# A change to a kernel

A Trainium2 kernel in raw Bass. Each change is traced through the code before it is run; then its result is given, and at the end why.

## The inputs

From the reference program:

~~~python
D_MODEL = 1024
BATCH = 1
SEQ = 512
DEPTH = 1
HEAD_DIM = 64
ATTN_WIDTH = D_MODEL // 2
N_ATTN_HEADS = ATTN_WIDTH // HEAD_DIM
N_KV_HEADS = 2
KV_WIDTH = N_KV_HEADS * HEAD_DIM
WINDOW = 128
BLOCK = 128
ROPE_THETA = 500000.0
ROTARY_DIM = HEAD_DIM // 4
POOL_WINDOWS = (2, 4, 8, 16)
N_POOL_GROUPS = len(POOL_WINDOWS)
POOL_WIDTH = D_MODEL // 2
POOL_GROUP_WIDTH = POOL_WIDTH // N_POOL_GROUPS
MIX_WIDTH = ATTN_WIDTH + POOL_WIDTH
IN_WIDTH = ATTN_WIDTH + 2 * KV_WIDTH + POOL_WIDTH
D_FF = 2816
EPS = 1e-6
DEPTH_2 = 2
CHUNK = 64
ROPE_THETA_2 = 10000.0
A_Q_HEADS = (D_MODEL // 2) // HEAD_DIM
A_KV_HEADS = A_Q_HEADS // 4
A_WINDOW = 128
A_PREV_CHUNKS = A_WINDOW // CHUNK
B_KEY_DIM = 128
B_VAL_DIM = 128
B_HEADS = (D_MODEL // 2) // B_VAL_DIM
B_BLOCK = 32
C_HEADS = D_MODEL // HEAD_DIM
C_PREV_CHUNKS = 8
REL_CLIP = 128
CONV_WIDTH = 3
A_Q_DIM = A_Q_HEADS * HEAD_DIM
A_KV_DIM = A_KV_HEADS * HEAD_DIM
B_QK_DIM = B_HEADS * B_KEY_DIM
B_V_DIM = B_HEADS * B_VAL_DIM
def setup_inputs(seed=0):
    out = dict(first_inputs(seed))
    for name, value in second_inputs(seed + 1).items():
        if name != "x":
            out[name + "_2"] = value
    return out
def setup_inputs(seed=0):
    import zlib
    import numpy as np
    out = dict(_drawn_inputs(seed))
    spreads = {}
    factors = {'sink_logits': 64.0, 'even_sinks_2': 64.0, 'hgrn_norm_w_2': 7.749, 'ffn_conv_b_2': 3.335}
    for name, (base, spread) in spreads.items():
        noise = np.random.default_rng([zlib.crc32(name.encode()), seed]).standard_normal(out[name].shape)
        drawn = base * np.exp(spread * noise) if base else spread * noise
        out[name] = jnp.asarray(drawn.astype(out[name].dtype))
    for name, factor in factors.items():
        out[name] = (out[name] * factor).astype(out[name].dtype)
    return out
~~~

## The kernel

This version passes the check below. Parts that the changes do not touch are left out, as marked.

~~~python
import concourse.bass as bass
import numpy as np
from concourse import mybir
from contextlib import ExitStack
F32 = mybir.dt.float32
F32R = mybir.dt.float32r
U32 = mybir.dt.uint32
ALU = mybir.AluOpType
ACT = mybir.ActivationFunctionType
P = 128
T = 512
D = 1024
KD = D // P
F = 2816
KF = F // P
NB = T // P
# ... lines 17 to 19 left out
PAIR = 2 * KD * P
# ... lines 21 to 36 left out
NVEC = _c
# ... lines 38 to 50 stand in the diff
PAIR_TILES = []
for _s in STAGES:
    _s.q0, _s.g0 = _q, _g
# ... lines 54 to 57 left out
BY = {s.name: s for s in STAGES}
for _n, _x, _r in (("up1", 0, 0), ("in1", 1, 1), ("up2", 2, 2), ("in2", 3, 4), ("up3", 4, 6), ("in3", 5, 8), ("up4", 6, 10)):
    BY[_n].x_index, BY[_n].stat = _x, _r
# ... lines 61 to 63 left out
    BY[_n].x_index, BY[_n].stat, BY[_n].next_norm, BY[_n].factor = _x, _r, (COL[_v] if _v else None), _f
NW = COL["norm_w_2"]
BARRIERS = {
    "down2": dict(kind="final", col=COL["final_norm"], next_col=NW + 0 * KD, x_index=3, stat=4, h0=0),
    "out2": dict(kind="post", col=NW + 1 * KD, next_col=NW + 2 * KD, x_index=4, stat=6, h0=8),
    "down3": dict(kind="post", col=NW + 3 * KD, next_col=NW + 4 * KD, x_index=5, stat=8, h0=16),
    "out3": dict(kind="post", col=NW + 5 * KD, next_col=NW + 6 * KD, x_index=6, stat=10, h0=24),
# ... lines 71 to 80 stand in the diff
    for _h in range(_a["heads"]):
        for _n in range(NB):
# ... lines 83 to 88 left out
def chunk(t, m, width=T):
    if isinstance(m, int):
        return t[:, m * width:(m + 1) * width]
    return t[:, bass.ds(m * width, width)]
def column(t, c):
    return t[:, c:c + 1] if isinstance(c, int) else t[:, bass.ds(c, 1)]
def repeat(eng, n, body, first=0, last=0):
    first = min(first, n)
    last = min(last, n - first)
# ... lines 98 to 107 left out
def build(nc, x_t, vecs, weights, mixer_consts, pool_tab, small_consts, pool_w, sinks, rel_bias, out_t, scratch, skew, stop=None):
    names = [s.name for s in STAGES]
    stages = STAGES if stop is None else STAGES[:names.index(stop) + 1]
    last_pair = stages[-1].q0 + stages[-1].pairs
# ... lines 112 to 118 stand in the diff
            t = at(name, [P, words], dt, place[0])
            place[0] += (words * 4 + 31) // 32 * 32
            return t
        def sem(name):
            return ctx.enter_context(nc.semaphore(name))
        act_at = place[0]
        act = new("act", 2 * KF * T, F32R)
        x_at = place[0]
        x_split = new("x_split", 2 * KD * T, F32R)
        h = new("h", KD * T)
        raw = new("raw", 2 * PAIR)
        w_hi = new("w_hi", 2 * PAIR, F32R)
        w_lo = new("w_lo", 2 * PAIR, F32R)
# ... lines 132 to 137 left out
        ssum = new("ssum", T)
        rstd = new("rstd", T)
# ... lines 140 to 143 left out
        arena_words = (place[0] - base + 3) // 4
# ... lines 145 to 151 stand in the diff
        mask = mconst[:, 2 * T:2 * T + 384]
        perm = mconst[:, 2 * T + 384:3 * T]
        pick = [mconst[:, 3 * T + g * P:3 * T + (g + 1) * P] for g in range(2)]
# ... lines 155 to 170 stand in the diff
        csum = up_at("csum", T + 1 + 2 * PAD, 19)
        pool_e = up_at("pool_e", T + 1, 21)
        hf, hq, hg, hv = (proj[:, k * T:(k + 4) * T] for k in (0, 4, 8, 12))
        he, hk, hc = up_at("he", 4 * T, 28), up_at("hk", 4 * T, 32), up_at("hc", 4 * T, 40)
# ... lines 175 to 185 stand in the diff
        hi_rounded = sem("hi_rounded")
        lo_rounded = sem("lo_rounded")
        pair_done = sem("pair_done")
        evacuated = sem("evacuated")
# ... lines 190 to 198 left out
        x_ready = sem("x_ready")
# ... lines 200 to 205 left out
        rstd_ready = sem("rstd_ready")
# ... lines 207 to 213 left out
        const_landed = sem("const_landed")
        tab_landed = sem("tab_landed")
        sink_landed = sem("sink_landed")
        rope_ps = sem("rope_ps")
        rope_done = sem("rope_done")
        kdup_done = sem("kdup_done")
        v_ps = sem("v_ps")
        v_done = sem("v_done")
        scores_ps = sem("scores_ps")
        neg_max = sem("neg_max")
# ... lines 224 to 227 left out
        weighed = sem("weighed")
        far_ready = sem("far_ready")
        csum_done = sem("csum_done")
        csum_used = sem("csum_used")
# ... lines 232 to 237 stand in the diff
        hg_sig = sem("hg_sig")
# ... lines 239 to 261 left out
        NEG, ROW, INV = (tiny[:, 16 * k:16 * (k + 1)] for k in range(3))
# ... lines 263 to 318 stand in the diff
                u = step - LAG_T
                if 0 <= u < len(units):
                    nk = units[u][4]
                    pe.wait_ge(probs_normed, u0 + u + 1)
# ... lines 323 to 329 stand in the diff
                    c, hh, n, lo, nk = units[u]
# ... lines 331 to 350 stand in the diff
                for g in range(4):
                    pe.wait_ge(pool_diff, g + 1)
                    pe.matmul(bank(4 + g), pw[:, g * P:(g + 1) * P], pool_d[g][:, :], start=True, stop=True).then_inc(pool_ps, 1)
# ... lines 354 to 365 stand in the diff
                    eng.wait_ge(probs_t_ps, u0 + u + 1)
                    if u >= 2:
                        eng.wait_ge(weighed, u0 + u - 1)
                    w = units[u][4] * P
                    eng.activation(prob_t[:, (u % 2) * T:(u % 2) * T + w], bank(3 + u % 2)[:, 0:w], ACT.Copy).then_inc(probs_t, 1)
# ... lines 371 to 389 stand in the diff
                    eng.activation(chunk(mix_hi, 4 + g), bank(4 + g), ACT.Copy, scale=column(vec, COL["pool_scale"] + g))\
                        .then_inc(mix_hi_ready, 1)
        def attention_dve(eng, a, link):
            at_, units = ATTENTIONS[a], ATTENTIONS[a]["units"]
            u0, nc_ = at_["u0"], at_["heads"] // 2
            eng.wait_ge(evacuated, projected(a))
            eng.wait_ge(const_landed, 16 * (a + 1))
# ... lines 397 to 401 left out
            def rotated(out, plain, turned, done, count):
                link(eng.tensor_tensor(rot_a[:, :], plain, cos, ALU.mult))
                link(eng.tensor_tensor(rot_b[:, :], turned, sin, ALU.mult))
                eng.tensor_tensor(out, rot_a[:, :], rot_b[:, :], ALU.add).then_inc(done, 1)
                eng.wait_ge(done, count)
            def rotate(c):
                eng.wait_ge(rope_ps, 6 * a + 2 + c + 1)
                rotated(chunk(proj, at_["q"] + c), chunk(proj, at_["q"] + c), bank(7), rope_done, 4 * a + c + 1)
            def window_sums(g):
                if g:
                    eng.wait_ge(csum_used, g)
# ... lines 413 to 423 stand in the diff
                    c, hh, n, lo, nk = units[u]
# ... lines 425 to 431 stand in the diff
                    k = stat_col(c, hh, n)
# ... lines 433 to 446 stand in the diff
                    eng.wait_ge(mix_hi_ready, KD * a + c + 1)
# ... lines 448 to 454 stand in the diff
            if a == 0:
                for g in range(4):
                    eng.wait_ge(mix_hi_ready, 4 + g + 1)
                    eng.scalar_tensor_tensor(chunk(mix_lo, 4 + g), bank(4 + g), column(vec, COL["pool_scale"] + g),
                                             chunk(mix_hi, 4 + g).bitcast(F32), ALU.mult, ALU.subtract).then_inc(mix_ready, 1)
        def pool_gpsimd(eng):
            for g, w in enumerate(POOL_WINDOWS):
# ... lines 462 to 467 left out
                eng.tensor_tensor(pool_e[:, :], pool_e[:, :], ptab[:, g * TAIL:g * TAIL + T + 1], ALU.mult).then_inc(pool_step, 1)
                eng.wait_ge(pool_step, 2 * g + 1)
                eng.tensor_tensor(pool_d[g][:, :], pool_e[:, 0:T], pool_e[:, 1:T + 1], ALU.add).then_inc(pool_step, 1)
                eng.wait_ge(pool_step, 2 * g + 2)
                eng.tensor_tensor(pool_d[g][:, :], pool_d[g][:, :], chunk(proj, 6 + g), ALU.subtract).then_inc(pool_diff, 1)
        def skewed(hd):
# ... lines 474 to 492 stand in the diff
            for hd in range(4):
                for n in range(NB):
                    ins = pe.transpose(bank(4 + hd)[:, n * P:(n + 1) * P], src[:, hd * T + n * P:hd * T + (n + 1) * P], ident)
                ins.then_inc(hg_tp, 1)
        def hgrn_pe(pe):
            pe.wait_ge(mix_ready, KD + 4)
            pe.wait_ge(hg_q, 3)
            def mean_square(hd):
                pe.wait_ge(hg_osq, hd + 1)
                for n in range(NB):
                    ins = pe.matmul(bank(7)[:, n:n + 1], osq[:, n * P:(n + 1) * P], mean_head[:, 0:1], start=True, stop=True)
# ... lines 504 to 571 left out
            def split(hd):
                eng.wait_ge(hg_norm, hd + 1)
                eng.activation(chunk(mix_hi, 4 + hd), up[:, :], ACT.Copy).then_inc(mix_hi_ready, 1)
# ... lines 575 to 719 left out
        def _(pe):
# ... lines 721 to 725 left out
            def mean_squares(r):
                pe.wait_ge(vec_landed, 32)
                pe.wait_ge(ssum_ready, KD * (r + 1))
                for n in range(NB):
                    ins = pe.matmul(bank(STATS_BANK)[:, n:n + 1], ssum[:, n * P:(n + 1) * P], mean_d[:, 0:1], start=True, stop=True)
                ins.then_inc(ms_ready, 1)
            def spread_roots(r):
                pe.wait_ge(diag_ready, r + 1)
                pe.matmul(bank(STATS_BANK), mean_d, rstd[:, :], start=True, stop=True).then_inc(spread, 1)
            def product(b, hi, lo, rhs_hi, rhs_lo, start, stop):
                pe.matmul(bank(b), hi, rhs_hi, start=start, stop=False)
                pe.matmul(bank(b), hi, rhs_lo, start=False, stop=False)
# ... lines 738 to 752 stand in the diff
                    stats_at = 2 if st.name in ("up1", "in1", "up2") else 4
                    def body(i, u=2, st=st, r_hi=r_hi, r_lo=r_lo, ready=ready, mixed=mixed, stats_at=stats_at):
                        for s in range(u):
                            slot, pair_bank = (st.q0 + s) % 2, (st.g0 + s) % 2
                            wait(pe, lo_rounded, st.q0 + s + 1 + 2 * i)
                            wait(pe, evacuated, st.g0 + s - 1 + 2 * i)
# ... lines 759 to 811 left out
        def round_weights(eng, q, i, per):
            slot = q % 2
            wait(eng, raw_landed[slot], 16 * (q // 2 + 1) + 8 * per * i)
            wait(eng, pair_done, q - 1 + per * i)
            n = PAIR_TILES[q] * P
            w = slice(slot * PAIR, slot * PAIR + n)
            eng.activation(w_hi[:, w], raw[:, w], ACT.Copy).then_inc(hi_rounded, 1)
        def rest_weights(eng, q, i, per):
            slot = q % 2
            wait(eng, hi_rounded, q + 1 + per * i)
            n = PAIR_TILES[q] * P
            w = slice(slot * PAIR, slot * PAIR + n)
            eng.tensor_tensor(w_lo[:, w], raw[:, w], w_hi[:, w].bitcast(F32), ALU.subtract).then_inc(lo_rounded, 1)
        def square(eng, r, m, src, parity):
            wait_act(eng, ssum_ready, KD * r + m - 1)
            eng.activation(chunk(sq, parity), src, ACT.Square).then_inc(sq_ready, 1)
        def add_square(eng, r, m, parity):
            wait(eng, sq_ready, KD * r + m + 1)
            wait(eng, ssum_ready, KD * r + m)
            eng.tensor_tensor(ssum[:, :], ssum[:, :], chunk(sq, parity), ALU.add).then_inc(ssum_ready, 1)
# ... lines 832 to 847 left out
        def _(eng):
            def root(r):
                wait(eng, ms_ready, r + 1)
                eng.activation(std4, bank(STATS_BANK)[:, 0:NB], ACT.Sqrt, bias=lbs[:, 31:32]).then_inc(std_ready, 1)
# ... lines 852 to 861 left out
            for st in stages:
                if st.name == "out1":
                    attention_act(eng, 0)
# ... lines 865 to 872 stand in the diff
                f0 = KF * ("up1", "up2", "up3", "up4").index(st.name) if st.name.startswith("up") else 0
# ... lines 874 to 884 left out
                def pair_step(i, s, per, st=st, f0=f0):
# ... lines 886 to 905 left out
# ... lines 906 to 912 stand in the diff
# ... lines 913 to 933 left out
        def _(eng):
            steps = [0]
            def link(ins):
                steps[0] += 1
                ins.then_inc(dve_step, 1)
                eng.wait_ge(dve_step, steps[0])
            def inverse(r):
                wait(eng, std_ready, r + 1)
                link(eng.reciprocal(inv4, std4))
                eng.scalar_tensor_tensor(rstd[:, :].rearrange("p (n t) -> p n t", t=P), ident[:, None, :].to_broadcast([P, NB, P]),
                                         float(D), inv4[:, :, None].to_broadcast([P, NB, P]), ALU.mult, ALU.mult)\
                    .then_inc(diag_ready, 1)
                wait(eng, spread, r + 1)
# ... lines 947 to 953 left out
            for st in stages:
                if st.name == "out1":
                    attention_dve(eng, 0, link)
# ... lines 957 to 964 stand in the diff
                    eng.tensor_copy(rstd[:, :], bank(STATS_BANK)).then_inc(rstd_ready, 1)
                    eng.wait_ge(rstd_ready, ("up1", "in1", "up2", "in2", "up3", "in3", "up4").index(st.name) + 1)
# ... lines 967 to 982 left out
                def pair_step(i, s, per, st=st, f0=f0, conv0=conv0, layer=layer):
# ... lines 984 to 1016 left out
                    elif st.kind == "in" or s % 2:
                        wait_act(eng, pair_done, done)
                        ms = [2 * s + 4 * i, 2 * s + 1 + 4 * i] if st.kind == "in" else [s // 2 + 2 * i]
                        for k, m in enumerate(ms):
                            if st.evac == "add":
                                ins = eng.scalar_tensor_tensor(chunk(h, m), bank(b + k), st.factor, chunk(h, m), ALU.mult, ALU.add)
                            else:
                                ins = eng.tensor_copy(chunk(y, m), bank(b + k))
# ... lines 1025 to 1031 left out
                    if st.evac in ("silu", "conv"):
# ... lines 1033 to 1039 stand in the diff
                            if st.name == "in2":
# ... lines 1041 to 1070 left out
        def _(eng):
# ... lines 1072 to 1078 left out
            eng.wait_ge(table_landed, 48)
# ... lines 1080 to 1096 stand in the diff
                        wait(eng, scaled_ready, bar["h0"] - 8 + m + 1)
                        eng.tensor_tensor(chunk(h, m), chunk(h, m), (gate, gated)[m % 2][:, :], ALU.add).then_inc(h_ready, 1)
            if stop is not None:
                eng.wait_ge(evacuated, stages[-1].g0 + stages[-1].groups)
# ... lines 1101 to 1109 left out
def lay_out(inputs):
# ... lines 1111 to 1114 left out
    def tiles(w):
        k, m = w.shape
# ... lines 1117 to 1122 stand in the diff
    w["up1"] = twin(a["ffn1_w_gate"][0], a["ffn1_w_up"][0])
# ... lines 1124 to 1128 left out
    w["in2"] = pairs(tiles(a["even_w_in_2"][0])[IN2_ORDER])
# ... lines 1130 to 1137 stand in the diff
    arrays["pool_w"] = a["pool_w"][0].transpose(1, 0, 2).reshape(P, 4 * P)
# ... lines 1139 to 1204 left out
~~~

## The check

Each version is built for the chip and then run in the instruction-level simulator with its race detector on. The run must end, and the outputs must be finite and agree with the reference within bounds. A version can fail by a data race, a semaphore race, a deadlock, NaN or inf, wrong values, a read of memory that it has not written, or a refusal by the build. The simulator fills memory that was never written with NaN and refuses most reads of bytes that still belong to an earlier tile.

## Change 1, to the kernel above

~~~diff
--- before.py
+++ after.py
@@ -38,13 +38,14 @@
 class Stage:
     def __init__(self, name, kind, pairs, groups, evac):
         self.name, self.kind, self.pairs, self.groups, self.evac = name, kind, pairs, groups, evac
+        self.woven = evac in ("stream", "split")
 STAGES = [
     Stage("up1", "in", KF, KF, "silu"), Stage("down1", "down", 2 * KD, KD, "add"),
     Stage("in1", "in", 5, 5, "project"), Stage("out1", "in", KD // 2, KD // 2, "add"),
     Stage("up2", "in", KF, KF, "silu"), Stage("down2", "down", 2 * KD, KD, "add"),
     Stage("in2", "in", 11, 11, "project"), Stage("out2", "in", KD // 2, KD // 2, "hold"),
     Stage("up3", "in", KF, KF, "conv"), Stage("down3", "down", 2 * KD, KD, "hold"),
-    Stage("in3", "in", 12, 12, "project"), Stage("out3", "in", KD // 2, KD // 2, "hold"),
+    Stage("in3", "in", 12, 24, "stream"), Stage("out3", "in", KD // 2, 2 * KD, "split"),
     Stage("up4", "in", KF, KF, "conv"), Stage("down4", "down", 2 * KD, KD, "hold"),
 ]
 _q = _g = 0
@@ -71,10 +72,13 @@
     "down4": dict(kind="post", col=NW + 7 * KD, next_col=None, x_index=None, stat=None, h0=32),
 }
 IN2_ORDER = [*range(10, 14), *range(6, 10), *range(18, 22), *range(14, 18), *range(0, 6)]
+IN3_ORDER = [t for c in range(KD) for t in (c, KD + c, 2 * KD + c)]
+FIRST = 6
+SLOT = 6
+SLOTS_BEFORE = 4
 ATTENTIONS = [
     dict(heads=8, grouped=True, back=1, ahead=1, q=0, k=4, v=5),
     dict(heads=8, grouped=True, back=1, ahead=0, q=16, k=20, v=21),
-    dict(heads=16, grouped=False, back=NB, ahead=0, q=0, k=8, v=16),
 ]
 for _i, _a in enumerate(ATTENTIONS):
     _a["units"] = []
@@ -112,7 +116,7 @@
     with ExitStack() as ctx:
         base = nc.sbuf_base
         place = [(base + 31) // 32 * 32]
-        SLOT = T * 4
+        ROOM = T * 4
         def at(name, shape, dt, offset):
             return nc.alloc_sbuf_tensor_at(name, shape, dt, offset=offset)
         def new(name, words, dt=F32):
@@ -145,7 +149,7 @@
         ctx.enter_context(nc.sbuf_tensor("arena", [P, arena_words], F32))
         ident, mean_d, mean_head = small[:, 0:P], small[:, P:2 * P], small[:, 2 * P:3 * P]
         proj = at("proj", [P, 24 * T], F32, act_at)
-        mconst = at("mconst", [P, 4 * T], F32, act_at + 24 * SLOT)
+        mconst = at("mconst", [P, 4 * T], F32, act_at + 24 * ROOM)
         mix_hi = act[:, 28 * T:36 * T]
         mix_lo = act[:, 36 * T:44 * T]
         cos, sin = mconst[:, 0:T], mconst[:, T:2 * T]
@@ -155,16 +159,16 @@
         pick_perm = [mconst[:, 3 * T + (2 + g) * P:3 * T + (3 + g) * P] for g in range(2)]
         squares = at("squares", [P, KD * T], F32, act_at)
         y = at("y", [P, KD * T], F32, x_at)
-        xs = lambda n, words, k: at(n, [P, words], F32, x_at + k * SLOT)
+        xs = lambda n, words, k: at(n, [P, words], F32, x_at + k * ROOM)
         rot_a, rot_b = xs("rot_a", T, 0), xs("rot_b", T, 1)
         kdup = xs("kdup", 2 * T, 2)
         v_tok = xs("v_tok", 2 * T, 4)
         spare = [xs(f"spare{k}", T, k) for k in (0, 1, 14, 15)]
         near = [xs(f"near{k}", T, k) for k in range(6, 12)]
-        score = [near[:2] + [spare[s]] for s in (2, 2, 0)]
-        prob = [near[2:] + [spare[s]] for s in (3, 3, 1)]
+        score = near[:2] + [spare[2]]
+        prob = near[2:] + [spare[3]]
         prob_t = xs("prob_t", 2 * T, 12)
-        up_at = lambda n, words, k: at(n, [P, words], F32, act_at + k * SLOT)
+        up_at = lambda n, words, k: at(n, [P, words], F32, act_at + k * ROOM)
         pw = up_at("pw", 4 * P, 11)
         pool_d = [up_at(f"pool_d{g}", T, k) for g, k in enumerate((10, 12, 13, 23))]
         ptab = up_at("ptab", 4 * TAIL, 14)
@@ -175,11 +179,17 @@
         state = [xs("state0", 4 * T, 8), xs("state1", 4 * T, 12)]
         s_t = up_at("s_t", 2 * T, 20)
         osq = up_at("osq", T, 22)
-        biases = [up_at("bias0", T, 35), up_at("bias1", T, 43)]
         reset = up_at("reset", T, 23)
+        ring = up_at("ring", 9 * T, 0)
+        weigh = up_at("weigh", 4 * T, 9)
+        turned = up_at("turned", 4 * T, 13)
+        v_turned = up_at("v_turned", 2 * T, 17)
+        biases = up_at("biases", 4 * T, 19)
+        mask3 = up_at("mask3", P, 23)
         ps = ctx.enter_context(nc.psum_tensor("ps", [P, 8 * T], F32))
         bank = lambda b, n=1: ps[:, b * T:(b + n) * T]
         STATS_BANK, WARM_BANK = 4, 7
+        OUT_BANK, V_BANK, SCORE_BANK, TURN_BANK = 1, 3, 4, 6
         raw_landed = [sem(f"raw_landed{k}") for k in range(2)]
         x_landed = [sem(f"x_landed{k}") for k in range(X_LOADS)]
         vec_landed = sem("vec_landed")
@@ -232,6 +242,18 @@
         pool_diff = sem("pool_diff")
         pool_ps = sem("pool_ps")
         bias_landed = [sem(f"bias_landed{k}") for k in range(2)]
+        part_done = sem("part_done")
+        w_v_ps = sem("w_v_ps")
+        w_v_done = sem("w_v_done")
+        w_scores = sem("w_scores")
+        w_max = sem("w_max")
+        w_probs = sem("w_probs")
+        w_normed = sem("w_normed")
+        w_turned = sem("w_turned")
+        w_copied = sem("w_copied")
+        w_weighed = sem("w_weighed")
+        w_mix_hi = sem("w_mix_hi")
+        w_mix = sem("w_mix")
         bias_scaled = sem("bias_scaled")
         bias_ready = sem("bias_ready")
         table_landed = sem("table_landed")
@@ -263,56 +285,46 @@
         std4, inv4 = tiny[:, 112:116], tiny[:, 116:120]
         sink_col, neg_sink, decay = tiny[:, 80:96], tiny[:, 96:112], tiny[:, 128:192]
         lb_m, lb_e, lb_s, lb, lb_rest = (tiny[:, 192 + 8 * k:200 + 8 * k] for k in range(5))
-        IN = ("in1", "in2", "in3")
-        LAG_N, LAG_T, LAG_V, LAG_MIX, AHEAD = 2, 4, 5, 6, (3, 3, 9)
+        IN = ("in1", "in2")
+        LAG_N, LAG_T, LAG_V, LAG_MIX, AHEAD = 2, 4, 5, 6, (3, 3)
         def projected(a):
             s = BY[IN[a]]
             return s.g0 + s.groups
         def stat_col(c, hh, n):
             k = 8 * (c % 2) + 4 * hh + n
             return slice(k, k + 1)
-        def key_bias(a, c, hh, n, lo, nk):
-            if a < 2:
-                off = (lo - (n - 1)) * P
-                return mask[:, off:off + nk * P]
-            off = (NB - 1 - n) * P
-            return biases[hh][:, off:off + nk * P]
+        def key_bias(n, lo, nk):
+            off = (lo - (n - 1)) * P
+            return mask[:, off:off + nk * P]
         def attention_pe(pe, a):
             at_, units = ATTENTIONS[a], ATTENTIONS[a]["units"]
             u0, nc_ = at_["u0"], at_["heads"] // 2
             pe.wait_ge(evacuated, projected(a))
             pe.wait_ge(const_landed, 16 * (a + 1))
-            def values(c):
-                b = 3 if a < 2 else 7
-                src = at_["v"] + (c if a == 2 else 0)
+            def values():
+                src = at_["v"]
                 for n in range(NB):
-                    ins = pe.transpose(bank(b)[:, n * P:(n + 1) * P], proj[:, src * T + n * P:src * T + (n + 1) * P], ident)
+                    ins = pe.transpose(bank(3)[:, n * P:(n + 1) * P], proj[:, src * T + n * P:src * T + (n + 1) * P], ident)
                 ins.then_inc(v_ps, 1)
             def rotate(c):
                 pe.matmul(bank(7), perm, chunk(proj, at_["q"] + c), start=True, stop=True).then_inc(rope_ps, 1)
-            if a < 2:
-                for g in range(2):
-                    pe.matmul(bank(7 - 2 * g), pick[g], chunk(proj, at_["k"]), start=True, stop=True)
-                    pe.matmul(bank(6 - 2 * g), pick_perm[g], chunk(proj, at_["k"]), start=True, stop=True).then_inc(rope_ps, 1)
-                values(0)
-                pe.wait_ge(kdup_done, 2 * a + 1)
-                rotate(0)
-                pe.wait_ge(v_done, a + 1)
-            else:
-                values(0)
+            for g in range(2):
+                pe.matmul(bank(7 - 2 * g), pick[g], chunk(proj, at_["k"]), start=True, stop=True)
+                pe.matmul(bank(6 - 2 * g), pick_perm[g], chunk(proj, at_["k"]), start=True, stop=True).then_inc(rope_ps, 1)
+            values()
+            pe.wait_ge(kdup_done, 2 * a + 1)
+            rotate(0)
+            pe.wait_ge(v_done, a + 1)
             for step in range(len(units) + LAG_MIX + 1):
                 if step < len(units):
                     c, hh, n, lo, nk = units[step]
-                    if hh == 0 and n == 0 and a < 2:
+                    if hh == 0 and n == 0:
                         pe.wait_ge(rope_done, 4 * a + c + 1)
                         pe.wait_ge(kdup_done, 2 * a + 2)
                     if step >= 3:
                         pe.wait_ge(neg_max, u0 + step - 2)
                     rows = slice(64 * hh, 64 * hh + 64)
-                    if a < 2:
-                        k_ap = kdup[rows, (c // 2) * T + lo * P:(c // 2) * T + (lo + nk) * P]
-                    else:
-                        k_ap = proj[rows, (at_["k"] + c) * T + lo * P:(at_["k"] + c) * T + (lo + nk) * P]
+                    k_ap = kdup[rows, (c // 2) * T + lo * P:(c // 2) * T + (lo + nk) * P]
                     qs = (at_["q"] + c) * T + n * P
                     pe.matmul(bank(step % 3)[:, 0:nk * P], proj[rows, qs:qs + P], k_ap, start=True, stop=True)\
                         .then_inc(scores_ps, 1)
@@ -323,7 +335,7 @@
                     if u >= 2:
                         pe.wait_ge(probs_t, u0 + u - 1)
                     for j in range(nk):
-                        ins = pe.transpose(bank(3 + u % 2)[:, j * P:(j + 1) * P], prob[a][u % 5][:, j * P:(j + 1) * P], ident)
+                        ins = pe.transpose(bank(3 + u % 2)[:, j * P:(j + 1) * P], prob[u % 5][:, j * P:(j + 1) * P], ident)
                     ins.then_inc(probs_t_ps, 1)
                 u = step - LAG_V
                 if 0 <= u < len(units):
@@ -331,20 +343,15 @@
                     if hh == 0 and n == 0:
                         if c >= 2:
                             pe.wait_ge(mix_ready, KD * a + c - 1)
-                        if a == 2:
-                            pe.wait_ge(v_done, 2 + c + 1)
                     pe.wait_ge(probs_t, u0 + u + 1)
                     for j in range(nk):
-                        vc = (lo + j) * P + (64 * (c // 2) if a < 2 else (c % 2) * T + 64 * hh)
+                        vc = (lo + j) * P + 64 * (c // 2)
                         ins = pe.matmul(bank(5 + c % 2)[64 * hh:64 * hh + 64, n * P:(n + 1) * P], v_tok[:, vc:vc + 64],
                                         prob_t[:, (u % 2) * T + j * P:(u % 2) * T + (j + 1) * P], start=j == 0, stop=j == nk - 1)
                     ins.then_inc(weighed, 1)
                 c, e = divmod(step - AHEAD[a], 8)
                 if e == 0 and 0 <= c < nc_ - 1:
-                    if a < 2:
-                        rotate(c + 1)
-                    else:
-                        values(c + 1)
+                    rotate(c + 1)
             if a == 0:
                 pe.wait_ge(mix_ready, nc_)
                 pe.wait_ge(tab_landed, 32)
@@ -354,12 +361,8 @@
         def attention_act(eng, a):
             at_, units = ATTENTIONS[a], ATTENTIONS[a]["units"]
             u0, nc_ = at_["u0"], at_["heads"] // 2
-            def values(c):
-                eng.wait_ge(v_ps, (a if a < 2 else 2 + c) + 1)
-                if a == 2 and c >= 2:
-                    eng.wait_ge(weighed, u0 + 8 * (c - 1))
-                eng.activation(chunk(v_tok, c % 2 if a == 2 else 0), bank(7 if a == 2 else 3), ACT.Copy).then_inc(v_done, 1)
-            values(0)
+            eng.wait_ge(v_ps, a + 1)
+            eng.activation(chunk(v_tok, 0), bank(3), ACT.Copy).then_inc(v_done, 1)
             for step in range(len(units) + LAG_MIX + 1):
                 u = step - LAG_T
                 if 0 <= u < len(units):
@@ -371,19 +374,16 @@
                 if step < len(units):
                     c, hh, n, lo, nk = units[step]
                     k = stat_col(c, hh, n)
-                    w = nk * P + (a < 2)
+                    w = nk * P + 1
                     eng.wait_ge(neg_max, u0 + step + 1)
                     if step >= 5:
                         eng.wait_ge(probs_t_ps, u0 + step - 4)
-                    eng.activation(prob[a][step % 5][:, 0:w], score[a][step % 3][:, 0:w],
+                    eng.activation(prob[step % 5][:, 0:w], score[step % 3][:, 0:w],
                                    ACT.Exp, bias=NEG[:, k], scale=-1.0, accum_out=ROW[:, k]).then_inc(probs, 1)
                 c, e = divmod(step - 7 - LAG_MIX, 8)
                 if e == 0 and 0 <= c < nc_:
                     eng.wait_ge(weighed, u0 + 8 * c + 8)
                     eng.activation(chunk(mix_hi, c), bank(5 + c % 2), ACT.Copy).then_inc(mix_hi_ready, 1)
-                c, e = divmod(step - AHEAD[a], 8)
-                if e == 0 and 0 <= c < nc_ - 1 and a == 2:
-                    values(c + 1)
             if a == 0:
                 for g in range(4):
                     eng.wait_ge(pool_ps, g + 1)
@@ -413,11 +413,10 @@
                 u = chunk(proj, 6 + g)
                 link(eng.tensor_tensor_scan(csum[:, PAD + 1:PAD + 1 + T], gate[:, :], u, 0.0, ALU.mult, ALU.add))
                 eng.tensor_copy(csum[:, PAD + 1 + T:], csum[:, PAD + T:PAD + T + 1].to_broadcast([P, PAD])).then_inc(csum_done, 1)
-            if a < 2:
-                for g in range(2):
-                    eng.wait_ge(rope_ps, 6 * a + g + 1)
-                    rotated(chunk(kdup, g), bank(7 - 2 * g), bank(6 - 2 * g), kdup_done, 2 * a + g + 1)
-                rotate(0)
+            for g in range(2):
+                eng.wait_ge(rope_ps, 6 * a + g + 1)
+                rotated(chunk(kdup, g), bank(7 - 2 * g), bank(6 - 2 * g), kdup_done, 2 * a + g + 1)
+            rotate(0)
             for step in range(len(units) + LAG_MIX + 1):
                 u = step - LAG_N
                 if 0 <= u < len(units):
@@ -425,7 +424,7 @@
                     k = stat_col(c, hh, n)
                     eng.wait_ge(probs, u0 + u + 1)
                     link(eng.reciprocal(INV[:, k], ROW[:, k]))
-                    p = prob[a][u % 5][:, 0:nk * P]
+                    p = prob[u % 5][:, 0:nk * P]
                     eng.tensor_scalar(p, p, INV[:, k], None, ALU.mult).then_inc(probs_normed, 1)
                 if step < len(units):
                     c, hh, n, lo, nk = units[step]
@@ -433,14 +432,11 @@
                     eng.wait_ge(scores_ps, u0 + step + 1)
                     if step >= 3:
                         eng.wait_ge(probs, u0 + step - 2)
-                    if a == 2 and n == 0:
-                        eng.wait_ge(bias_ready, 2 * c + hh + 1)
                     s = 8 * a + 2 * c + hh
-                    if a < 2:
-                        eng.tensor_copy(score[a][step % 3][:, nk * P:nk * P + 1], neg_sink[:, s:s + 1])
-                    eng.tensor_tensor_reduce(out=score[a][step % 3][:, 0:nk * P], in0=bank(step % 3)[:, 0:nk * P],
-                                             in1=key_bias(a, c, hh, n, lo, nk), scale=-0.125,
-                                             scalar=neg_sink[:, s:s + 1] if a < 2 else 3e38, op0=ALU.add, op1=ALU.min,
+                    eng.tensor_copy(score[step % 3][:, nk * P:nk * P + 1], neg_sink[:, s:s + 1])
+                    eng.tensor_tensor_reduce(out=score[step % 3][:, 0:nk * P], in0=bank(step % 3)[:, 0:nk * P],
+                                             in1=key_bias(n, lo, nk), scale=-0.125,
+                                             scalar=neg_sink[:, s:s + 1], op0=ALU.add, op1=ALU.min,
                                              accum_out=NEG[:, k]).then_inc(neg_max, 1)
                 c, e = divmod(step - 7 - LAG_MIX, 8)
                 if e == 0 and 0 <= c < nc_:
@@ -448,7 +444,7 @@
                     eng.tensor_tensor(chunk(mix_lo, c), bank(5 + c % 2), chunk(mix_hi, c).bitcast(F32), ALU.subtract)\
                         .then_inc(mix_ready, 1)
                 c, e = divmod(step - AHEAD[a], 8)
-                if e == 0 and 0 <= c < nc_ - 1 and a < 2:
+                if e == 0 and 0 <= c < nc_ - 1:
                     rotate(c + 1)
                 if a == 0 and step % 8 == 2 and step // 8 < 4:
                     window_sums(step // 8)
@@ -474,19 +470,132 @@
             return skew[hd, 0:5 * P * P].rearrange("(p w) -> p w", w=5 * P)[:, P - 1:P - 1 + T]
         def bias_gpsimd(eng):
             for hd in range(16):
-                k = hd % 2
+                own = chunk(biases, hd % 4)
                 if hd == 0:
                     eng.wait_ge(table_landed, 64)
                     eng.wait_ge(const_landed, 48)
-                if hd >= 2:
-                    eng.wait_ge(neg_max, ATTENTIONS[2]["u0"] + 4 * (hd - 1))
-                eng.dma_start(biases[k][:, :], skewed(hd))\
-                    .then_inc(bias_landed[k], 16)
-                eng.wait_ge(bias_landed[k], 16 * (hd // 2 + 1))
-                eng.tensor_scalar(biases[k][:, :], biases[k][:, :], 8.0, None, ALU.mult).then_inc(bias_scaled, 1)
+                if hd >= 4:
+                    eng.wait_ge(w_max, 8 * (hd // 2 - 1))
+                eng.dma_start(own, skewed(hd)).then_inc(bias_landed[hd % 2], 16)
+                eng.wait_ge(bias_landed[hd % 2], 16 * (hd // 2 + 1))
+                eng.tensor_scalar(own, own, 8.0, None, ALU.mult).then_inc(bias_scaled, 1)
                 eng.wait_ge(bias_scaled, hd + 1)
-                own = biases[k][:, 3 * P:T]
-                eng.tensor_tensor(own, own, mask[:, 0:P], ALU.add).then_inc(bias_ready, 1)
+                eng.tensor_tensor(own[:, 3 * P:T], own[:, 3 * P:T], mask3[:, :], ALU.add).then_inc(bias_ready, 1)
+        IN3, OUT3 = BY["in3"], BY["out3"]
+        def split_block(g):
+            if g <= FIRST * KD:
+                i, k = divmod(g - 1, FIRST)
+                return i, k, k == FIRST - 1
+            i, k = divmod(g - 1 - FIRST * KD, KD - FIRST)
+            return KD + i, FIRST + k, k == KD - FIRST - 1
+        def split_wait(eng, st, g):
+            i = split_block(g)[0]
+            if g % (2 * KD) == 0:
+                eng.wait_ge(pair_done, st.q0 + g // (2 * KD))
+            else:
+                eng.wait_ge(part_done, IN3.groups // 2 + i + 1 - (i >= KD))
+        STEPS = KD * NB
+        def keys(c, n):
+            return (3 * c + 1) % 9 * T, (n + 1) * P
+        def weigh_at(u, hh):
+            return chunk(weigh, u % 2 * 2 + hh)
+        def turned_at(u):
+            return turned[:, u % 2 * 2 * T:(u % 2 + 1) * 2 * T].rearrange("p (a t) -> p a t", a=2)
+        def row_col(u, hh=0, n=1):
+            return slice(2 * (u % 4) + hh, 2 * (u % 4) + hh + n)
+        def slot_pe(pe, i):
+            u = i - 2
+            if 0 <= u < STEPS:
+                n = u % NB
+                pe.wait_ge(w_normed, u + 1)
+                if u >= 1:
+                    pe.wait_ge(w_copied, u)
+                for hh in range(2):
+                    for j in range(n + 1):
+                        ins = pe.transpose(bank(TURN_BANK + hh)[:, j * P:(j + 1) * P], weigh_at(u, hh)[:, j * P:(j + 1) * P], ident)
+                ins.then_inc(w_turned, 1)
+            if 0 <= i < STEPS:
+                c, n = divmod(i, NB)
+                if n == 0:
+                    pe.wait_ge(evacuated, IN3.g0 + 3 * c + 3)
+                if i >= 1:
+                    pe.wait_ge(w_max, 2 * i)
+                qs, (ks, w) = 3 * c % 9 * T + n * P, keys(c, n)
+                for hh in range(2):
+                    rows = slice(64 * hh, 64 * hh + 64)
+                    ins = pe.matmul(bank(SCORE_BANK + hh)[:, 0:w], ring[rows, qs:qs + P], ring[rows, ks:ks + w], start=True, stop=True)
+                ins.then_inc(w_scores, 1)
+                if n == 0:
+                    vs = (3 * c + 2) % 9 * T
+                    if c >= 1:
+                        pe.wait_ge(w_v_done, c)
+                    for j in range(NB):
+                        ins = pe.transpose(bank(V_BANK)[:, j * P:(j + 1) * P], ring[:, vs + j * P:vs + (j + 1) * P], ident)
+                    ins.then_inc(w_v_ps, 1)
+            u = i - 3
+            if 0 <= u < STEPS:
+                c, n = divmod(u, NB)
+                pe.wait_ge(w_copied, u + 1)
+                if n == 0:
+                    pe.wait_ge(w_v_done, c + 1)
+                    if c >= 1:
+                        pe.wait_ge(w_mix, c)
+                for j in range(n + 1):
+                    for hh in range(2):
+                        vc = c % 2 * T + j * P + 64 * hh
+                        ins = pe.matmul(bank(OUT_BANK)[64 * hh:64 * hh + 64, n * P:(n + 1) * P], v_turned[:, vc:vc + 64],
+                                        turned_at(u)[:, hh, j * P:(j + 1) * P], start=j == 0, stop=j == n)
+                ins.then_inc(w_weighed, 1)
+        def slot_act(eng, i):
+            u = i - 2
+            if 0 <= u < STEPS:
+                w = (u % NB + 1) * P
+                eng.wait_ge(w_turned, u + 1)
+                if u >= 2:
+                    eng.wait_ge(w_weighed, u - 1)
+                both = bank(TURN_BANK, 2).rearrange("p (a t) -> p a t", a=2)
+                eng.activation(turned_at(u)[:, :, 0:w], both[:, :, 0:w], ACT.Copy).then_inc(w_copied, 1)
+            c, n = divmod(i - 7, NB)
+            if n == 0 and 0 <= c < KD:
+                eng.wait_ge(w_weighed, NB * (c + 1))
+                eng.activation(chunk(mix_hi, c), bank(OUT_BANK), ACT.Copy).then_inc(w_mix_hi, 1)
+            if 0 <= i < STEPS:
+                c, n = divmod(i, NB)
+                w = (n + 1) * P
+                for hh in range(2):
+                    eng.wait_ge(w_max, 2 * i + hh + 1)
+                    eng.activation(weigh_at(i, hh)[:, 0:w], weigh_at(i, hh)[:, 0:w], ACT.Exp, bias=NEG[:, row_col(i, hh)], scale=-1.0,
+                                   accum_out=ROW[:, row_col(i, hh)]).then_inc(w_probs, 1)
+                if n == 0:
+                    eng.wait_ge(w_v_ps, c + 1)
+                    if c >= 2:
+                        eng.wait_ge(w_weighed, NB * (c - 1))
+                    eng.activation(chunk(v_turned, c % 2), bank(V_BANK), ACT.Copy).then_inc(w_v_done, 1)
+        def slot_dve(eng, i, link):
+            u = i - 1
+            if 0 <= u < STEPS:
+                w = (u % NB + 1) * P
+                eng.wait_ge(w_probs, 2 * u + 2)
+                link(eng.reciprocal(INV[:, row_col(u, 0, 2)], ROW[:, row_col(u, 0, 2)]))
+                for hh in range(2):
+                    p = weigh_at(u, hh)[:, 0:w]
+                    ins = eng.tensor_scalar(p, p, INV[:, row_col(u, hh)], None, ALU.mult)
+                ins.then_inc(w_normed, 1)
+            if 0 <= i < STEPS:
+                c, n = divmod(i, NB)
+                w, off = (n + 1) * P, (NB - 1 - n) * P
+                eng.wait_ge(w_scores, i + 1)
+                for hh in range(2):
+                    if n == 0:
+                        eng.wait_ge(bias_ready, 2 * c + hh + 1)
+                    bias = chunk(biases, c % 2 * 2 + hh)
+                    eng.tensor_tensor_reduce(out=weigh_at(i, hh)[:, 0:w], in0=bank(SCORE_BANK + hh)[:, 0:w],
+                                             in1=bias[:, off:off + w], scale=-0.125, scalar=3e38, op0=ALU.add, op1=ALU.min,
+                                             accum_out=NEG[:, row_col(i, hh)]).then_inc(w_max, 1)
+            c, n = divmod(i - 7, NB)
+            if n == 0 and 0 <= c < KD:
+                eng.wait_ge(w_mix_hi, c + 1)
+                eng.tensor_tensor(chunk(mix_lo, c), bank(OUT_BANK), chunk(mix_hi, c).bitcast(F32), ALU.subtract).then_inc(w_mix, 1)
         def state_col(b):
             return slice((b - 1) * P, b * P)
         def hgrn_transpose(pe, src):
@@ -738,15 +847,58 @@
                 return pe.matmul(bank(b), lo, rhs_hi, start=False, stop=stop)
             def tile_of(w, slot, t):
                 return w[:, slot * PAIR + t * P:slot * PAIR + (t + 1) * P]
+            def stream_pe(pe, st):
+                own = {2: TURN_BANK, 3: TURN_BANK + 1}
+                for g in range(1, KD * st.groups + 1):
+                    j, k = divmod(g - 1, KD)
+                    q = st.q0 + j // 2
+                    if k == 0 and j % 2 == 0:
+                        pe.wait_ge(lo_rounded, q + 1)
+                    if k == 0 and j not in own:
+                        pe.wait_ge(evacuated, st.g0 + j - 1)
+                    if j == 0:
+                        pe.wait_ge(x_ready, KD * st.x_index + k + 1)
+                    t = j % 2 * KD + k
+                    last = product(own.get(j, 2 * ((st.g0 + j) % 2)), tile_of(w_hi, q % 2, t), tile_of(w_lo, q % 2, t),
+                                   chunk(x_split, k), chunk(x_split, KD + k), k == 0, k == KD - 1)
+                    if k == KD - 1:
+                        last.then_inc(pair_done if j % 2 else part_done, 1)
+                    if g == 2 * KD + 2:
+                        mean_squares(st.stat)
+                    if g == 3 * KD:
+                        spread_roots(st.stat)
+                    if g % SLOT == 0:
+                        slot_pe(pe, g // SLOT - 1 - SLOTS_BEFORE)
+            def split_pe(pe, st):
+                for g in range(1, KD * KD + 1):
+                    i, k, end = split_block(g)
+                    q, t = st.q0 + (g - 1) // (2 * KD), (g - 1) % (2 * KD)
+                    if t == 0:
+                        pe.wait_ge(lo_rounded, q + 1)
+                    if k in (0, FIRST):
+                        pe.wait_ge(evacuated, st.g0 + i - 1)
+                    if i in (0, KD):
+                        pe.wait_ge(w_mix, k + 1)
+                    last = product(2 * ((st.g0 + i) % 2), tile_of(w_hi, q % 2, t), tile_of(w_lo, q % 2, t),
+                                   chunk(mix_hi, k), chunk(mix_lo, k), k in (0, FIRST), end)
+                    if t == 2 * KD - 1:
+                        last.then_inc(pair_done, 1)
+                    elif end:
+                        last.then_inc(part_done, 1)
+                    if g % SLOT == 0 and g <= FIRST * KD:
+                        slot_pe(pe, KD * IN3.groups // SLOT + g // SLOT - 1 - SLOTS_BEFORE)
             for st in stages:
                 if st.name == "out1":
                     attention_pe(pe, 0)
                 if st.name == "out2":
                     attention_pe(pe, 1)
                     hgrn_pe(pe)
+                if st.name == "in3":
+                    stream_pe(pe, st)
+                    continue
                 if st.name == "out3":
-                    attention_pe(pe, 2)
-                if st.kind == "in":
+                    split_pe(pe, st)
+                elif st.kind == "in":
                     mixed = st.evac in ("add", "hold")
                     r_hi, r_lo = (mix_hi, mix_lo) if mixed else (x_split[:, 0:KD * T], x_split[:, KD * T:])
                     ready = (mix_ready, KD * ("out1", "out2", "out3").index(st.name)) if mixed else (x_ready, KD * st.x_index)
@@ -865,8 +1017,25 @@
                 if st.name == "out2":
                     attention_act(eng, 1)
                     hgrn_act(eng)
+                if st.name == "in3":
+                    for g in range(1, KD * st.groups + 1):
+                        if g % SLOT == 0:
+                            slot_act(eng, g // SLOT - 1 - SLOTS_BEFORE)
+                        if g % (2 * KD) == 0:
+                            round_weights(eng, st.q0 + g // (2 * KD) + 1, 0, 0)
+                        if g == 2 * KD + 2:
+                            root(st.stat)
+                    continue
                 if st.name == "out3":
-                    attention_act(eng, 2)
+                    for g in range(1, KD * KD + 1):
+                        if g % SLOT == 0 and g <= FIRST * KD:
+                            slot_act(eng, KD * IN3.groups // SLOT + g // SLOT - 1 - SLOTS_BEFORE)
+                        if g % (2 * KD) == 0 and g < KD * KD:
+                            round_weights(eng, st.q0 + g // (2 * KD) + 1, 0, 0)
+                        i, _, end = split_block(g)
+                        if end and i >= KD:
+                            eng.wait_ge(evacuated, st.g0 + i + 1)
+                            square(eng, st.stat, i - KD, chunk(y, i - KD), i % 2)
                 if st.kind == "in" and st.evac in ("silu", "conv", "project"):
                     round_weights(eng, st.q0 + 2, 0, 0)
                     root(st.stat)
@@ -906,7 +1075,9 @@
                     if st.evac in ("silu", "conv"):
                         wait_act(eng, prod_ready, f0 + 1 + f)
                         eng.activation(chunk(act, f), prod[:, :], ACT.Copy).then_inc(prod_hi, 1)
-                if st.kind == "in":
+                if st.woven:
+                    pass
+                elif st.kind == "in":
                     def body(i, u=2, st=st):
                         for s in range(u):
                             pair_step(i, s, 2)
@@ -957,8 +1128,43 @@
                 if st.name == "out2":
                     attention_dve(eng, 1, link)
                     hgrn_dve(eng, link)
+                if st.name == "in3":
+                    for g in range(1, KD * st.groups + 1):
+                        if g % SLOT == 0:
+                            slot_dve(eng, g // SLOT - 1 - SLOTS_BEFORE, link)
+                        if g == 2 * KD + 2:
+                            inverse(st.stat)
+                            link(eng.tensor_copy(rstd[:, :], bank(STATS_BANK)))
+                        for j in (0, 1, 2) if g == 3 * KD else (g // KD - 1,) if g % KD == 0 and g > 3 * KD else ():
+                            if j % 2:
+                                eng.wait_ge(pair_done, st.q0 + j // 2 + 1)
+                            else:
+                                eng.wait_ge(part_done, j // 2 + 1)
+                            b = {2: TURN_BANK, 3: TURN_BANK + 1}.get(j, 2 * ((st.g0 + j) % 2))
+                            eng.tensor_tensor(chunk(ring, j % 9), bank(b), rstd[:, :], ALU.mult).then_inc(evacuated, 1)
+                        if g % (2 * KD) == 0:
+                            rest_weights(eng, st.q0 + g // (2 * KD) + 1, 0, 0)
+                    continue
                 if st.name == "out3":
-                    attention_dve(eng, 2, link)
+                    link(eng.memset(ssum[:, :], 0.0))
+                    for g in range(1, KD * KD + 1):
+                        if g % SLOT == 0 and g <= FIRST * KD:
+                            slot_dve(eng, KD * IN3.groups // SLOT + g // SLOT - 1 - SLOTS_BEFORE, link)
+                        i, _, end = split_block(g)
+                        m = i % KD
+                        if end:
+                            split_wait(eng, st, g)
+                            b = 2 * ((st.g0 + i) % 2)
+                            if i < KD:
+                                eng.tensor_copy(chunk(y, m), bank(b)).then_inc(evacuated, 1)
+                            else:
+                                eng.wait_ge(evacuated, st.g0 + m + 1)
+                                eng.tensor_tensor(chunk(y, m), bank(b), chunk(y, m), ALU.add).then_inc(evacuated, 1)
+                                if m:
+                                    add_square(eng, st.stat, m - 1, (m - 1) % 2)
+                        if g % (2 * KD) == 0 and g < KD * KD:
+                            rest_weights(eng, st.q0 + g // (2 * KD) + 1, 0, 0)
+                    add_square(eng, st.stat, KD - 1, (KD - 1) % 2)
                 if st.kind == "in" and st.evac in ("silu", "conv", "project"):
                     rest_weights(eng, st.q0 + 2, 0, 0)
                     inverse(st.stat)
@@ -1033,7 +1239,9 @@
                         wait(eng, prod_hi, f0 + 1 + f)
                         eng.tensor_tensor(chunk(act, KF + f), prod[:, :], chunk(act, f).bitcast(F32), ALU.subtract)\
                             .then_inc(act_ready, 1)
-                if st.kind == "in":
+                if st.woven:
+                    pass
+                elif st.kind == "in":
                     def body(i, u=2, st=st):
                         for s in range(u):
                             pair_step(i, s, 2)
@@ -1080,17 +1288,19 @@
             eng.dma_start(skew.rearrange("h (p w) -> h p w", w=5 * P + 1)[:, :, 0:5 * P],
                           scratch[:, None, :].to_broadcast([16, P, 5 * P])).then_inc(table_landed, 16)
             for st in stages:
+                if st.name == "in3":
+                    eng.wait_ge(pair_done, st.q0)
+                    eng.dma_start(mask3[:, :], mixer_consts[2][:, 2 * T:2 * T + P]).then_inc(const_landed, 16)
+                    bias_gpsimd(eng)
                 if st.evac == "project":
                     eng.wait_ge(pair_done, st.q0)
-                    a = ("in1", "in2", "in3").index(st.name)
+                    a = ("in1", "in2").index(st.name)
                     eng.dma_start(mconst[:, :], mixer_consts[a]).then_inc(const_landed, 16)
                     if a == 0:
                         eng.dma_start(ptab[:, :], pool_tab).then_inc(tab_landed, 16)
                         eng.dma_start(pw[:, :], pool_w).then_inc(tab_landed, 16)
                 if st.name == "out1":
                     pool_gpsimd(eng)
-                if st.name == "out3":
-                    bias_gpsimd(eng)
                 if st.name in BARRIERS and BARRIERS[st.name]["kind"] == "post":
                     bar = BARRIERS[st.name]
                     for m in range(KD):
@@ -1117,6 +1327,10 @@
         return w.reshape(k // P, P, m // P, P).transpose(2, 1, 0, 3).reshape(m // P, P, k)
     def pairs(t):
         return t.reshape(-1, 2, P, t.shape[-1]).transpose(0, 2, 1, 3).reshape(-1, P, 2 * t.shape[-1])
+    def split(t):
+        both = [t[:, :, :FIRST * P], t[:, :, FIRST * P:]]
+        cols = [b.transpose(1, 0, 2).reshape(P, -1) for b in both]
+        return np.concatenate(cols, axis=1).reshape(P, -1, PAIR).transpose(1, 0, 2)
     def twin(g, u):
         return pairs(np.stack([tiles(g), tiles(u)], axis=1).reshape(2 * KF, P, D))
     w = {}
@@ -1130,8 +1344,8 @@
     w["out2"] = pairs(tiles(a["even_w_out_2"][0]))
     w["up3"] = twin(a["ffn_w_up_2"][0][:, :F], a["ffn_w_up_2"][0][:, F:])
     w["down3"] = tiles(a["ffn_w_down_2"][0])
-    w["in3"] = pairs(tiles(a["odd_w_in_2"][0]))
-    w["out3"] = pairs(tiles(a["odd_w_out_2"][0]))
+    w["in3"] = pairs(tiles(a["odd_w_in_2"][0])[IN3_ORDER])
+    w["out3"] = split(tiles(a["odd_w_out_2"][0]))
     w["up4"] = twin(a["ffn_w_up_2"][1][:, :F], a["ffn_w_up_2"][1][:, F:])
     w["down4"] = tiles(a["ffn_w_down_2"][1])
     arrays = {"x_t": x_t, "vecs": vecs, **{f"w_{n}": v for n, v in w.items()}}
~~~

### Trace

1. The diff in order.
- Stage: `woven` flag. in3 becomes 12 pairs, 24 groups, "stream". out3 becomes 4 pairs, 16 groups, "split".
- Constants: IN3_ORDER, FIRST=6, SLOT=6, SLOTS_BEFORE=4. The third ATTENTIONS entry goes, and the local SLOT becomes ROOM.
- Buffers: ring, weigh, turned, v_turned, biases and mask3 at act chunks 0-23. score/prob lose their index. OUT 1, V 3, SCORE 4, TURN 6 name PSUM banks.
- Semaphores: part_done and the w_* family.
- attention_*: the a == 2 branches are removed.
- bias_gpsimd: four chunks, w_max waits, mask3.
- New: split_block, split_wait, slot_pe/act/dve, stream_pe, split_pe.
- PE, ACT, DVE stage loops: in3 has its own loop and `continue`; out3 has its own loop and then falls through with `pass`.
- GpSimd: mask3 DMA and biases move to in3. Host: in3 order and out3 split layout.

2. Space. ring covers chunks 0-8, weigh 9-12, turned 13-16, v_turned 17-18, biases 19-22, mask3 part of 23; mix_hi is 28-35 and mix_lo 36-43. All lie inside the 44 chunks of act and are disjoint. x_split stays intact during in3, which still reads it.

3. Banks in stream_pe. j=0,1 use banks 0/2, j=2 bank 6, j=3 bank 7, and j≥4 banks 0/2. j=4 at g=33 waits evacuated g0+3, which covers j=0..2. Could the first probability transposes hit bank 6 or 7 before j=2,3 leave? Slot i=2 (g=42) waits `w_normed` 1, set by DVE at g=36, after its evacuations at g=24 and g=32. Closed.

4. Bank 4 serves both statistics and scores. Statistics are written at g=18 and g=24, and DVE copies the bank out before evacuating j=0. The first scores, i=0 at g=30, wait `evacuated` g0+3. Ordered.

5. Does DVE block PE at g=18? `inverse` waits for spread, which PE issues at g=24. PE needs only pair q0+1 and unguarded j=2 up to there; lo_rounded for q0+2 is needed at g=33 and rest_weights runs on DVE at g=16. No cycle, provided q0 and q0+1 are rounded by down3, in unprinted lines.

6. Ring reuse. j=9 overwrites slot 0 at DVE g=80. DVE slot i=8 (g=78) has waited w_scores 9, beyond c=0's last score i=3 and its value transposes at i=0. The Trainium skill states matmuls complete in program order. In general j=3c is evacuated after slot 4c-4, while c-3 ends at 4c-9. Safe.

7. Slot handshakes. PE scores i wait w_max 2i, from DVE slot i-1. DVE slot i overwrites weigh(i%2) after w_scores i+1, which follows PE's transposes of u=i-2. turned(u) waits w_weighed u-1. PE u=4c waits w_mix c in slot 4c+3; DVE gives it in slot 4c+3 after scores that PE has already issued, and ACT needs w_weighed 4c from PE slot 4c+2. No cycle. row_col repeats every four u, with reads finished two slots later.

8. New operands. ACT reads banks 6-7 as a [P,2,w] pattern, and the skill permits reading several PSUM banks in one instruction. DVE reduces have one PSUM tensor input and one SBUF input. GpSimd touches only SBUF. All legal.

9. Biases. hd=4 reuses chunk 0 after w_max 8, which is all four n of c=0 for both heads. The mask3 DMA raises const_landed to 48, which is awaited. The in3 wait on pair_done q0 protects the old act data. Fine.

10. in3 makes 192/6 = 32 slots, so i ends at 27, where w_mix becomes 6. out3's k=0..5 need w_mix 1..6. Its eight slots are i=28..35, giving w_mix 7 at i=31 and 8 at i=35 (g=48); g=49 and g=50 need 7 and 8. Satisfied.

11. split_wait. in3 leaves part_done at 12. i=0..6 give 13..19, i=7 ends at g=48 (pair_done), i=8 expects 12+9-1=20, and i=15 ends at g=64 (pair_done). Counts agree. The host layout puts tile g-1 at (m, k) as split_block does: for i=1, k=0, g=7, tile 6. Agrees.

12. Rounding after out3. g=48 rounds q0+4, which is up4's first pair; g=64 is excluded. Whether up4.q0+1 is rounded depends on unprinted lines behind the barrier. Left open.

13. Waits and increments lost through in3's `continue` on DVE. The old path ran `inverse`, then `eng.tensor_copy(rstd[:, :], bank(STATS_BANK)).then_inc(rstd_ready, 1)`, then `eng.wait_ge(rstd_ready, ("up1", "in1", "up2", "in2", "up3", "in3", "up4").index(st.name) + 1)`. The new in3 uses `link(eng.tensor_copy(rstd[:, :], bank(STATS_BANK)))`, which increments dve_step. Its own read of rstd is ordered by link, but rstd_ready gains nothing.

14. Does up4's wait account for that? No hunk changes the tuple. Increments: up1 1, in1 2, up2 3, in2 4, up3 5, in3 none, up4 6. up4 is index 6 in the tuple, so it waits for 7. DVE would stop right after its own copy.

15. Could another increment fill the gap? The target is index plus one, exactly one increment per listed stage. In the passing code an extra earlier increment would let each wait pass before its own copy, defeating its purpose. No printed line adds one in in3, out3 or `inverse`. DVE is then stuck in up4: no evacuations, PE stops at `wait(pe, evacuated, ...)`, ACT starves.

16. Weighing. The woven attention, its banks, ring, biases and weight order hold together in the printed lines. The fault met on every schedule is rstd_ready: six increments against a wait for seven at up4. The rounding of up4.q0+1 is only an open point and would also show as a hang. The forecast is a deadlock.

Verdict before the run: it deadlocks (chance of passing: 5 in 100).

### Result

The version deadlocked.

~~~text
DeadlockException: Deadlock detected!
simulate(): machine quiescent with 15 timeline(s) still parked — deadlock:
  The program has branches, so an instruction said to be still to come may never run.
  Core 0: DVE is stuck at I-10029 (EventSemaphore, just before kernel.py:1199): rstd_ready (Sem127) is 6 and must be >= 7. Everything found on this core that a
~~~

## Trying a fix

Steps 13 and 14 found this fault: DVE parks on Sem127, `rstd_ready`, at 6 against 7, which is the `up4` wait. A repair can supply the missing increment of `in3`. Restoring it, rather than shortening the tuple, also keeps the old count for any left-out waiter.

~~~diff
--- before.py
+++ after.py
@@ -1135,5 +1135,6 @@
                         if g == 2 * KD + 2:
                             inverse(st.stat)
-                            link(eng.tensor_copy(rstd[:, :], bank(STATS_BANK)))
+                            eng.tensor_copy(rstd[:, :], bank(STATS_BANK)).then_inc(rstd_ready, 1)
+                            eng.wait_ge(rstd_ready, 6)
                         for j in (0, 1, 2) if g == 3 * KD else (g // KD - 1,) if g % KD == 0 and g > 3 * KD else ():
                             if j % 2:
~~~

After `in2` and `up3` the count is 5, so the copy in `in3` makes it 6 and the copy in `up4` makes it 7. The wait for 6 orders the copy before DVE reads `rstd`, as `link` did. DVE reached the `up4` copy, so the woven stages and the first statistics of `up4` did not hang. Wrong values, or a fault later in `up4` or `down4`, could still have been hidden, but a pass is more likely. Chance of passing: 85 in 100.

The patched version passed the check.

The run confirms the cause and the count: with one increment from `in3`, `up4` reaches its wait for 7 and the check passes; the patched version was not run on a chip. The patch cures the fault. `eng.wait_ge(rstd_ready, 6)` keeps the ordering that `link` gave, so no overlap and no part of the change is given up.

## Why change 1 failed

The rule comes from the code: each stage in the tuple `("up1", "in1", "up2", "in2", "up3", "in3", "up4")` owes one increment of `rstd_ready`, because the wait target is the index plus one. Before the change, `in3` had evac "project" and so took the shared path, whose copy gave its increment. A chip would be harmed too: by the code nothing can raise the semaphore after DVE parks, and the Trainium skill's guide to debugging hangs lists unsatisfiable semaphore waits among the usual causes of a hang (not run).

The trace in hindsight. The trace's forecast was right, and by the true cause. Steps 13 and 14 decided the case, and both hold.

One detail of step 1 is false, without weight for the verdict: ACT and DVE pass over the shared body of `out3` with `pass`, while on PE `split_pe(pe, st)` is the first branch of the `if`/`elif` chain.

Step 12 left the rounding of `up4`'s second pair open on left-out lines. The patched version has the same rounding lines and passed, so this was no fault in the simulator. Step 5 leaned on unprinted `down3` lines in the same way. Step 15 inferred from the tuple that no unseen line adds an increment, and the reported 6 bears it out.

To carry over. When a stage leaves a shared path for its own loop with `continue`, list every semaphore that the shared path raised for it, and recompute each later wait whose target counts those increments, such as one set by the stage's position in a fixed list.
